# A change to a kernel

A Trainium2 kernel in raw Bass. Each change is traced through the code before it is run; then its result is given, and at the end why.

## The inputs

From the reference program:

~~~python
D_MODEL = 1024
BATCH = 1
SEQ = 1024
DEPTH = 1
D_MIX = D_MODEL
ATTN_WIDTH = D_MIX // 2
CONV_WIDTH = D_MIX - ATTN_WIDTH
DV = 128
N_ATTN_HEADS = ATTN_WIDTH // DV
DK = DV // 2
ROT_DIM = DK // 4
ROPE_THETA = 500000.0
Q_COLS = N_ATTN_HEADS * 2 * DK
K_COLS = N_ATTN_HEADS * 2 * DK
V_COLS = N_ATTN_HEADS * DV
IN_COLS = Q_COLS + K_COLS + V_COLS + 3 * CONV_WIDTH
CONV_K = 3
Q_BLOCK = 128
NORM_EPS = 1e-6
N_GROUPS = 4
EXPERTS_PER_GROUP = 8
N_EXPERTS = N_GROUPS * EXPERTS_PER_GROUP
TOP_K = 2
D_FF_EXPERT = D_MODEL // 2
MOE_BLOCK = 256
kernel_name = "hymba_diffattn_shortconv_hiermoe"
_drawn_inputs = setup_inputs
def setup_inputs(seed: int = 0) -> dict:
    key = jax.random.key(seed)
    ks = jax.random.split(key, 24)
    f32 = jnp.float32
    def nrm(k, shape, scale):
        return jax.random.normal(k, shape, f32) * scale
    def gain(k, shape):
        return 1.0 + 0.02 * jax.random.normal(k, shape, f32)
    x = jax.random.normal(ks[0], (BATCH, SEQ, D_MODEL), f32)
    offsets = jax.random.randint(ks[1], (BATCH, 1), 0, 1024, dtype=jnp.int32)
    positions = (offsets + jnp.arange(SEQ, dtype=jnp.int32)[None, :]).astype(jnp.int32)
    return {
        "x": x,
        "positions": positions,
        "attn_norm_gain": gain(ks[2], (DEPTH, D_MODEL)),
        "w_in": nrm(ks[3], (DEPTH, D_MODEL, IN_COLS), D_MODEL ** -0.5),
        "q_norm_gain": gain(ks[4], (DEPTH, DK)),
        "k_norm_gain": gain(ks[5], (DEPTH, DK)),
        "lambda_q1": nrm(ks[6], (DEPTH, DK), 0.1),
        "lambda_k1": nrm(ks[7], (DEPTH, DK), 0.1),
        "lambda_q2": nrm(ks[8], (DEPTH, DK), 0.1),
        "lambda_k2": nrm(ks[9], (DEPTH, DK), 0.1),
        "subln_gain": gain(ks[10], (DEPTH, DV)),
        "conv_w": nrm(ks[11], (DEPTH, CONV_K, CONV_WIDTH), CONV_K ** -0.5),
        "conv_out_gain": gain(ks[12], (DEPTH, CONV_WIDTH)),
        "w_out": nrm(ks[13], (DEPTH, D_MIX, D_MODEL), D_MIX ** -0.5),
        "ffn_norm_gain": gain(ks[14], (DEPTH, D_MODEL)),
        "w_group_router": nrm(ks[15], (DEPTH, D_MODEL, N_GROUPS), D_MODEL ** -0.5),
        "w_expert_router": nrm(ks[16], (DEPTH, N_GROUPS, D_MODEL, EXPERTS_PER_GROUP), D_MODEL ** -0.5),
        "w_gate": nrm(ks[17], (DEPTH, N_EXPERTS, D_MODEL, D_FF_EXPERT), D_MODEL ** -0.5),
        "w_up": nrm(ks[18], (DEPTH, N_EXPERTS, D_MODEL, D_FF_EXPERT), D_MODEL ** -0.5),
        "w_down": nrm(ks[19], (DEPTH, N_EXPERTS, D_FF_EXPERT, D_MODEL), D_FF_EXPERT ** -0.5),
    }
def setup_inputs(seed=0):
    import zlib
    import numpy as np
    out = dict(_drawn_inputs(seed))
    spreads = {}
    factors = {'q_norm_gain': 3.172,
     'k_norm_gain': 3.496,
     'lambda_q1': 2.882,
     'lambda_k2': 6.07,
     'subln_gain': 11.991,
     'conv_out_gain': 10.747,
     'ffn_norm_gain': 6.108}
    for name, (base, spread) in spreads.items():
        noise = np.random.default_rng([zlib.crc32(name.encode()), seed]).standard_normal(out[name].shape)
        drawn = base * np.exp(spread * noise) if base else spread * noise
        out[name] = __import__('jax').numpy.asarray(drawn.astype(out[name].dtype))
    for name, factor in factors.items():
        out[name] = (out[name] * factor).astype(out[name].dtype)
    return out
~~~

## The kernel

This version passes the check below. Parts that the changes do not touch are left out, as marked.

~~~python
from contextlib import ExitStack
import concourse.bass as bass
from concourse import mybir
F32 = mybir.dt.float32
F32R = mybir.dt.float32r
BF16 = mybir.dt.bfloat16
U32 = mybir.dt.uint32
I32 = mybir.dt.int32
ALU = mybir.AluOpType
ACT = mybir.ActivationFunctionType
AX = mybir.AxisListType
P = 128
T = 1024
D = 1024
# ... lines 15 to 31 left out
E = GROUPS * PER_GROUP
FF = 512
FC = FF // P
# ... lines 35 to 38 left out
SLOTS = 96
# ... lines 40 to 44 left out
RING = 15
HI = 4
# ... lines 47 to 74 left out
def layer_kernel(nc, x, positions, attn_norm_gain, w_in, q_norm_gain, k_norm_gain, lambda_q1,
# ... lines 76 to 78 left out
    with ctx:
# ... lines 80 to 85 left out
        ps = ctx.enter_context(nc.psum_tensor("banks", [P, 8, 512], F32))
# ... lines 87 to 184 left out
        hid = [at(f"hid{b}", 180 + 2 * b, [SLOTS, FC, P]) for b in range(2)]
        hidT_hi = [at(f"hidT_hi{b}", 184 + 1.5 * b, [P, FC, SLOTS], F32R) for b in range(2)]
        hidT_lo = [at(f"hidT_lo{b}", 187 + 1.5 * b, [P, FC, SLOTS], F32R) for b in range(2)]
        silu = at("silu", 190, [SLOTS, FF])
        y_sb = [at(f"y_sb{b}", 192 + 4 * b, [SLOTS, D]) for b in range(2)]
# ... lines 190 to 192 left out
        spare_hT = at("spare_hT", 171, [P, FC, SLOTS])
# ... lines 194 to 226 left out
        def load_part(eng, e, q, buffer, done):
# ... lines 228 to 231 left out
            else:
                rows_of = w_down[0, bass.ds(e, 1)].rearrange("a (p c) n -> p (a c) n", c=FC)
# ... lines 234 to 241 left out
        s.ps, s.ident, s.ident_b, s.causal_b, s.before_b, s.ones_b = ps, ident, ident_b, causal_b, before_b, ones_b
# ... lines 243 to 274 left out
        s.w_spare, s.y_sb, s.hidT_hi, s.rT_hi, s.silu = w_spare, y_sb, hidT_hi, rT_hi, silu
        s.hidT_lo, s.rT_lo, s.hid, s.spare_xT = hidT_lo, rT_lo, hid, spare_xT
# ... lines 277 to 280 left out
def front(nc, sem, s, later, spare):
    ps = s.ps
# ... lines 283 to 449 left out
    with nc.Block() as block:
# ... lines 451 to 675 left out
        def _(act):
# ... lines 677 to 681 left out
            def round_x(t):
                act.wait_ge(xn_turned, t + 1)
                act.copy(tile_of(s.xT_hi, t).rearrange("p (a c) q -> p a c q", a=2),
# ... lines 685 to 701 left out
            def take_projection(p):
# ... lines 703 to 708 left out
                act.copy(v_of(t, h), ps[:, p % 2, 256:384]).then_inc(v_copied, 1)
            def round_k(p):
                h, t = head_tile(p)
                act.wait_ge(k_turned, p + 1)
                act.copy(k_of(t, h), ps[:, 6 + p % 2, 0:256].rearrange("p (m q) -> p m q", m=2)).then_inc(k_hi_ready, 1)
            def copy_c(n):
# ... lines 715 to 718 left out
                act.copy(s.c_sb[:], ps[:, 2 + n % 2, :]).then_inc(c_copied, 1)
            def round_qt(g):
                act.wait_ge(q_turned, g + 1)
                act.copy(s.qt_hi[g % 2][:], ps[:, 5, 256:512].rearrange("p (m q) -> p m q", m=2)).then_inc(qt_hi_ready, 1)
# ... lines 723 to 728 left out
            def copy_maps(g, part):
# ... lines 730 to 734 left out
                act.copy(s.mapsT[:, 4 * part:4 * part + n, :], ps[:, 4, 0:n * P].rearrange("p (k q) -> p k q", q=P)).then_inc(
# ... lines 736 to 749 left out
            def round_mc(i):
# ... lines 751 to 754 left out
                act.copy(s.mc_hi[:], s.mixC[:, :, t * P:(t + 1) * P]).then_inc(mc_hi_ready, 1)
# ... lines 756 to 771 left out
            def copy_hnT(i, part):
# ... lines 773 to 775 left out
                act.copy(s.hnT[:, 4 * part:4 * part + 4, :], ps[:, h_bank(i, part), :].rearrange("p (c q) -> p c q", q=P)).then_inc(hnT_copied, 1)
# ... lines 777 to 793 left out
            def split_hi(i):
                act.wait_ge(s.loaded[i], s.landed(i))
                act.copy(s.w_hi[i][:], s.raw[i][:]).then_inc(s.hi_ready, 1)
# ... lines 797 to 839 left out
            for g in range(SLOTS_2):
# ... lines 841 to 863 left out
                for k in chunks_at(g):
                    act.wait_ge(wo_in[0], 16)
                    act.copy(s.wo_hi[:, wo_at(k), :], s.wo_raw[:, wo_at(k), :]).then_inc(wo_hi_ready, 1)
# ... lines 867 to 1261 left out
        def _(pe):
# ... lines 1263 to 1270 left out
            def project(p):
                h, t = head_tile(p)
                hi, lo = tile_of(s.xT_hi, t), tile_of(s.xT_lo, t)
# ... lines 1274 to 1278 left out
                for c in range(KC):
                    if t == 0:
                        pe.wait_ge(q_lo_ready, KC * h + c + 1)
                    pe.matmul(o, hi[:, c, :], s.q_hi[:, c, :], start=(c == 0), stop=False)
                    pe.matmul(o, hi[:, c, :], s.q_lo[:, c, :], start=False, stop=False)
                    ins = pe.matmul(o, lo[:, c, :], s.q_hi[:, c, :], start=False, stop=(c == KC - 1))
# ... lines 1285 to 1390 left out
            def multiply_out(i, q):
# ... lines 1392 to 1410 left out
                for k in range(4):
# ... lines 1412 to 1414 left out
                    hi = s.mc_hi[:, k, :] if q < 2 else s.ma_hi[i % 2][:, k, :]
                    lo = s.mc_lo[:, k, :] if q < 2 else s.ma_lo[i % 2][:, k, :]
                    pe.matmul(o, hi, s.wo_hi[:, kk, cols], start=(q < 2 and k == 0), stop=False)
                    pe.matmul(o, hi, s.wo_lo[:, kk, cols], start=False, stop=False)
                    ins = pe.matmul(o, lo, s.wo_hi[:, kk, cols], start=False, stop=(q >= 2 and k == 3))
# ... lines 1420 to 1574 left out
    x.entry = place(s.at, large, "entry_s", [P, TOP_K * NT, 2, SPARE])
    x.in_slot = place(s.at, large, "in_slot_s", [P, TOP_K * NT, SLOTS])
    x.passed = place(s.at, large, "passed", [P, SPARE, E])
    x.which = place(s.at, large, "which", [P, TOP_K * NT, E])
    x.beyond = place(s.at, large, "beyond", [P, TOP_K * NT, MORE])
    return x
def spare_count(dve, do, s, x):
    mul, add = ALU.mult, ALU.add
    row = lambda a, k, m: a.unsqueeze(1).to_broadcast([P, k, m])
    col = lambda a, k, m: a.unsqueeze(2).to_broadcast([P, k, m])
    do(dve.tensor_tensor(x.over[:], col(s.cnt[:], E, MORE), row(s.full[:], E, MORE), ALU.is_gt))
    do(dve.reduce_sum(x.extra[:], x.over[:], axis=AX.X))
    do(dve.memset(x.ones_e[:], 1.0))
    do(dve.tensor_tensor_scan(x.ends[:], x.ones_e[:], x.extra[:], 0.0, mul, add))
    do(dve.tensor_copy(s.spare_n[:], x.ends[:, E - 1:E]))
def spare_places(dve, do, s, x):
    mul, add, sub = ALU.mult, ALU.add, ALU.subtract
    row = lambda a, k, m: a.unsqueeze(1).to_broadcast([P, k, m])
    col = lambda a, k, m: a.unsqueeze(2).to_broadcast([P, k, m])
    do(dve.tensor_tensor(x.starts[:], x.ends[:], x.extra[:], sub))
    do(dve.tensor_tensor(x.passed[:], row(x.ends[:], SPARE, E), col(s.iota_b[:], SPARE, E), ALU.is_le))
    do(dve.reduce_sum(x.spare_f[:], x.passed[:], axis=AX.X))
    do(dve.tensor_scalar(s.spare_e[:], x.spare_f[:], E - 1.0, None, ALU.min))
def spare_choices(dve, do, s, x):
    n = TOP_K * NT
    mul, add = ALU.mult, ALU.add
    flat = lambda a: a.rearrange("p k t -> p (k t)")
    row = lambda a, k, m: a.unsqueeze(1).to_broadcast([P, k, m])
    col = lambda a, k, m: a.unsqueeze(2).to_broadcast([P, k, m])
    do(dve.tensor_tensor(x.which[:], s.hot[:].rearrange("p k t e -> p (k t) e"), row(x.starts[:], n, E), mul))
    do(dve.reduce_sum(x.first[:], x.which[:], axis=AX.X))
    do(dve.tensor_tensor(x.beyond[:], col(flat(s.slot[:]), n, MORE), row(s.full[:], n, MORE), ALU.is_ge))
    do(dve.reduce_sum(x.nth[:], x.beyond[:], axis=AX.X))
    do(dve.scalar_tensor_tensor(flat(s.slot[:]), x.nth[:], -float(SLOTS), flat(s.slot[:]), mul, add))
    do(dve.tensor_scalar(x.later[:], x.nth[:], 1.0, None, ALU.min))
    do(dve.tensor_tensor(x.first[:], x.first[:], x.nth[:], add))
    do(dve.tensor_tensor(x.first[:], x.first[:], x.later[:], mul))
    do(dve.tensor_scalar(x.first[:], x.first[:], -1.0, None, add))
def spare_parts(dve, do, s, x):
    n = TOP_K * NT
    eq, mul = ALU.is_equal, ALU.mult
    flat = lambda a: a.rearrange("p k t -> p (k t)")
    col = lambda a, k, m: a.unsqueeze(2).to_broadcast([P, k, m])
    do(dve.tensor_tensor(x.in_slot[:], col(flat(s.slot[:]), n, SLOTS), s.iota_r[:].unsqueeze(1).to_broadcast([P, n, SLOTS]), eq))
    do(dve.tensor_tensor(x.in_block[:], col(x.first[:], n, SPARE), s.iota_b[:].unsqueeze(1).to_broadcast([P, n, SPARE]), eq))
    for k in range(TOP_K):
        part = slice(k * NT, (k + 1) * NT)
        do(dve.tensor_tensor(x.entry[:, part, 0, :], x.in_block[:, part, :], col(s.tok[:], NT, SPARE), mul))
    do(dve.tensor_tensor(x.entry[:, :, 1, :], x.in_block[:], col(flat(s.weight[:]), n, SPARE), mul))
def spare_columns(dve, do, s, x):
    do(dve.tensor_copy(x.table_f[:], s.ps[0:SLOTS, 3, 0:2 * SPARE].rearrange("p (a b) -> p a b", a=2)))
    do(dve.tensor_scalar(s.table_i[:, E:], x.table_f[:, 0, :], float(NO_TOKEN), None, ALU.add))
    do(dve.tensor_copy(s.table_w[:, E:], x.table_f[:, 1, :]))
def experts(nc, sem, s):
    ps = s.ps
    rows_in = s.rows_in
    scattered = sem("scattered")
    rows_turned = [sem(f"rows_turned{n}") for n in range(2)]
    rT_hi_ready = sem("rT_hi_ready")
    rT_lo_ready = sem("rT_lo_ready")
    silu_ready = sem("silu_ready")
    hid_ready = sem("hid_ready")
    hid_turned = sem("hid_turned")
    hT_hi_ready = sem("hT_hi_ready")
    hT_lo_ready = sem("hT_lo_ready")
    y_ready = sem("y_ready")
    spare_steps = sem("spare_steps")
    spare_counted = sem("spare_counted")
    sp_tab = spare_rooms(s)
    AHEAD = 2
    SPARE_TURN, SPARE_STEPS = 6, 5
    def tile_of(t, p):
        return PLACE.get((t, p) if p < 4 else (t - 1, p))
    def half(n):
        return slice(n * KC // 2, (n + 1) * KC // 2)
    def rows_bank(e, n):
        return 5 if e == 0 and n == 1 else 4
    def turned_rows(e, n):
        return ps[:, rows_bank(e, n), :].rearrange("p (c q) -> p c q", q=P)[:, :, 0:SLOTS]
    def turned_hid():
# ... lines 1655 to 1660 stand in the diff
            s.load_tile(sp, i)
    def gpsimd(pool):
        last_row = pool.to_reg(T - 1)
        def gather(e):
            pool.wait_ge(rows_turned[1], e - 1)
            pool.indirect_dma_start(
                out=s.rows[e % 2][:].rearrange("p c q -> p (c q)"), out_offset=None, in_=s.xn2_rows,
                in_offset=bass.IndirectOffsetOnAxis(ap=s.table_i[:, e:e + 1], axis=0),
                bounds_check=last_row, oob_is_err=False).then_inc(rows_in[e % 2], 16)
        def scatter(e):
            pool.wait_ge(y_ready, e + 1 if e < E - 1 else e + 2)
            if e >= 1:
                pool.wait_ge(scattered, e * 16)
            pool.indirect_dma_start(
                out=s.out_rows, out_offset=bass.IndirectOffsetOnAxis(ap=s.table_i[:, e:e + 1], axis=0),
                in_=s.y_sb[e % 2][:], in_offset=None, bounds_check=last_row, oob_is_err=False,
                compute_op=ALU.add).then_inc(scattered, 16)
        for e in range(E):
            if e + 2 < E:
                gather(e + 2)
            if e >= 2:
                scatter(e - 2)
        for e in range(E - 2, E):
            scatter(e)
    def scalar(act):
        def split_hi(i):
            if i >= HI:
                act.wait_ge(s.loaded[i % RING], s.landed(i))
                act.wait_ge(s.used, i - HI + 1)
                act.copy(s.w_hi[i % HI][:], s.raw[i % RING][:]).then_inc(s.hi_ready, 1)
        def round_rows(e, n):
            act.wait_ge(rows_turned[n], e + 1)
            act.copy(s.rT_hi[e % 2][:, half(n), :], turned_rows(e, n)).then_inc(rT_hi_ready, 1)
        def activate(e):
            act.wait_ge(s.used, PLACE[e, 2] + 1)
            act.activation(s.silu[:], ps[0:SLOTS, gate_banks(e), :], ACT.Silu).then_inc(silu_ready, 1)
        def round_hid(e):
            act.wait_ge(hid_turned, e + 1)
            act.copy(s.hidT_hi[e % 2][:], turned_hid()).then_inc(hT_hi_ready, 1)
        def copy_y(e):
            act.wait_ge(s.used, PLACE[e, 5] + 1)
            if e >= 2:
                act.wait_ge(scattered, (e - 1) * 16)
            act.copy(s.y_sb[e % 2][:].rearrange("p (a n) -> p a n", a=2), ps[0:SLOTS, 2:4, :]).then_inc(y_ready, 1)
        round_rows(0, 0)
        round_rows(0, 1)
        for t in range(E):
            for p in range(6):
                i = tile_of(t, p)
                if i is not None:
                    split_hi(i)
                if p == 0 and 1 <= t:
                    round_rows(t, 1)
                    activate(t - 1)
                if p == 3 and t + 1 < E:
                    round_rows(t + 1, 0)
                if p == 2 and t >= 2:
                    copy_y(t - 2)
                if p == 3 and 1 <= t:
                    round_hid(t - 1)
        split_hi(tile_of(E, 4))
        activate(E - 1)
        split_hi(tile_of(E, 5))
        round_hid(E - 1)
# ... lines 1725 to 1731 stand in the diff
            if i >= AHEAD:
                dve.wait_ge(s.hi_ready, i + 1)
                dve.tensor_tensor(s.w_lo[i % RING][:], s.raw[i % RING][:], s.w_hi[i % HI][:].bitcast(F32),
                                  ALU.subtract).then_inc(s.lo_ready, 1)
        def low_rows(e, n):
            dve.wait_ge(rT_hi_ready, 2 * e + n + 1)
            dve.tensor_tensor(s.rT_lo[e % 2][:, half(n), :], turned_rows(e, n), s.rT_hi[e % 2][:, half(n), :].bitcast(F32),
                              ALU.subtract).then_inc(rT_lo_ready, 1)
        def hidden(e):
            dve.wait_ge(silu_ready, e + 1)
            dve.wait_ge(s.used, PLACE[e, 3] + 1)
            dve.scalar_tensor_tensor(s.hid[e % 2][:].rearrange("s c p -> s p c"),
                                     s.silu[:].rearrange("s (p c) -> s p c", c=FC), s.table_w[:, e:e + 1],
                                     ps[0:SLOTS, gate_banks(e) + 1, :].rearrange("s (p c) -> s p c", c=FC),
                                     ALU.mult, ALU.mult).then_inc(hid_ready, 1)
        def low_hid(e):
            dve.wait_ge(hT_hi_ready, e + 1)
            dve.tensor_tensor(s.hidT_lo[e % 2][:], turned_hid(), s.hidT_hi[e % 2][:].bitcast(F32),
                              ALU.subtract).then_inc(hT_lo_ready, 1)
        for t in range(E):
            for p in range(6):
                i = tile_of(t, p)
                if t == 0 and p == 0:
                    low_rows(0, 0)
                    low_rows(0, 1)
                if i is not None:
                    split_lo(i)
                if p == 0 and 1 <= t < E:
                    low_rows(t, 1)
                if p == 1 and 1 <= t <= E:
                    hidden(t - 1)
                if p == 3 and t + 1 < E:
                    low_rows(t + 1, 0)
                if p == 3 and 1 <= t <= E:
                    low_hid(t - 1)
# ... lines 1767 to 1779 stand in the diff
                pe.wait_ge(rows_in[e % 2], (e // 2 + 1) * 16)
            if e >= 1:
                pe.wait_ge(rT_lo_ready, 2 * e + n)
            for c in range(KC // 2):
                ins = pe.transpose(ps[:, rows_bank(e, n), c * P:c * P + SLOTS], s.rows[e % 2][:, n * KC // 2 + c, :], s.ident[0:SLOTS, 0:SLOTS])
            ins.then_inc(rows_turned[n], 1)
        def turn_hid(e):
            pe.wait_ge(hid_ready, e + 1)
            pe.wait_ge(rT_lo_ready, 2)
            if e >= 1:
                pe.wait_ge(hT_lo_ready, e)
            for c in range(FC):
                ins = pe.transpose(ps[:, 5, c * P:c * P + SLOTS], s.hid[e % 2][:, c, :], s.ident[0:SLOTS, 0:SLOTS])
            ins.then_inc(hid_turned, 1)
        def gate_up(e, q):
            i = PLACE[e, q]
            if q == 0:
                pe.wait_ge(rT_lo_ready, 2 * e + 1)
            if q == 2:
                pe.wait_ge(rT_lo_ready, 2 * e + 2)
            pe.wait_ge(s.lo_ready, i + 1)
            hi = s.w_hi[i % HI][:].rearrange("p (c n) -> p c n", c=4)
            lo = s.w_lo[i % RING][:].rearrange("p (c n) -> p c n", c=4)
            o = ps[0:SLOTS, gate_banks(e) + q % 2, :]
            for c4 in range(4):
                c = 4 * (q // 2) + c4
                pe.matmul(o, s.rT_hi[e % 2][:, c, :], hi[:, c4, :], start=(c == 0), stop=False)
                pe.matmul(o, s.rT_hi[e % 2][:, c, :], lo[:, c4, :], start=False, stop=False)
                ins = pe.matmul(o, s.rT_lo[e % 2][:, c, :], hi[:, c4, :], start=False, stop=(c == KC - 1))
            ins.then_inc(s.used, 1)
        def down(e, q):
# ... lines 1811 to 1817 stand in the diff
            lo = s.w_lo[i % RING][:].rearrange("p (c n) -> p c n", c=2)
# ... lines 1819 to 1829 stand in the diff
        for t in range(E + 1):
            if t < E:
                gate_up(t, 0)
            if t + 1 < E:
                turn_rows(t + 1, 0)
            if t < E:
                gate_up(t, 1)
            if 1 <= t < E:
                turn_hid(t - 1)
            if t < E:
                gate_up(t, 2)
                gate_up(t, 3)
            if t + 1 < E:
                turn_rows(t + 1, 1)
            if t >= 1:
                down(t - 1, 4)
                if t == E - 1:
                    turn_hid(t)
                down(t - 1, 5)
    x = sp_tab
    x.scattered, x.y_ready, x.counted = scattered, y_ready, spare_counted
    x.steps, x.steps_done = spare_steps, SPARE_STEPS
    x.sync, x.gpsimd, x.scalar, x.vector, x.tensor = sync, gpsimd, scalar, vector, tensor
    return x
def spare_blocks(nc, sem, s, x):
    ps = s.ps
    spare_idx = sem("spare_idx")
    spare_rows = sem("spare_rows")
    spare_loaded = [sem(f"spare_loaded{k}") for k in range(3)]
    spare_turned = sem("spare_turned")
    spare_xT_ready = sem("spare_xT_ready")
    spare_gated = sem("spare_gated")
    spare_silu = sem("spare_silu")
    spare_hid = sem("spare_hid")
    spare_hid_turned = sem("spare_hid_turned")
    spare_hT_ready = sem("spare_hT_ready")
    spare_down = sem("spare_down")
    spare_y = sem("spare_y")
    spare_waited = sem("spare_waited")
    spare_known = sem("spare_known")
    def each(eng, body, first=None):
        eng.wait_ge(x.counted, 1)
        n = eng.value_load(s.spare_n[0:1, 0:1], min_val=0, max_val=SPARE)
        with eng.If(n > 0):
            if first is not None:
                first()
            with eng.Fori(0, SPARE) as i:
                with eng.If(n > i):
                    body(i)
            eng.nop()
        eng.nop()
    def before_done(eng, i):
        eng.wait_ge(x.scattered, i * 16 + E * 16)
    def sync(sp):
        def body(i):
            before_done(sp, i)
            e = sp.value_load(s.spare_e[0:1, bass.ds(i, 1)], min_val=0, max_val=E - 1)
            for q in range(6):
                s.load_part(sp, e, q, s.raw[q], spare_loaded[q // 2])
        def known():
            sp.wait_ge(spare_known, 1)
        each(sp, body, known)
    def gpsimd(pool):
        last_row = pool.to_reg(T - 1)
        def body(i):
            pool.wait_ge(spare_idx, i * 2 + 1)
            pool.sem_inc(spare_waited, 1)
            pool.indirect_dma_start(
                out=s.rows[0][:].rearrange("p c q -> p (c q)"), out_offset=None, in_=s.xn2_rows,
                in_offset=bass.IndirectOffsetOnAxis(ap=s.idx_spare[:, 0:1], axis=0),
                bounds_check=last_row, oob_is_err=False).then_inc(spare_rows, 16)
            pool.wait_ge(spare_y, i + 1)
            pool.sem_inc(spare_waited, 1)
            pool.indirect_dma_start(
                out=s.out_rows, out_offset=bass.IndirectOffsetOnAxis(ap=s.idx_spare[:, 0:1], axis=0),
                in_=s.y_sb[0][:], in_offset=None, bounds_check=last_row, oob_is_err=False,
                compute_op=ALU.add).then_inc(x.scattered, 16)
            before_done(pool, i + 1)
        each(pool, body)
    def scalar(act):
# ... lines 1910 to 1913 left out
    def vector(dve):
# ... lines 1915 to 1925 left out
        def body(i):
# ... lines 1927 to 1934 left out
            dve.scalar_tensor_tensor(s.hid[0][:].rearrange("s c p -> s p c"),
                                     s.silu[:].rearrange("s (p c) -> s p c", c=FC), s.w_spare[:],
                                     ps[0:SLOTS, 1, :].rearrange("s (p c) -> s p c", c=FC),
# ... lines 1938 to 1941 left out
            dve.tensor_copy(s.y_sb[0][:].rearrange("p (a n) -> p a n", a=2), ps[0:SLOTS, 2:4, :]).then_inc(spare_y, 1)
        each(dve, body, tables)
    def tensor(pe):
        def body(i):
# ... lines 1946 to 1957 left out
            for c in range(FC):
# ... lines 1959 to 1961 left out
            for c in range(FC):
                pe.wait_ge(spare_loaded[2], i * 32 + 32)
                w = s.raw[4 + c // 2][:].rearrange("p (c n) -> p c n", c=2)
                for n in range(2):
                    ins = pe.matmul(ps[0:SLOTS, 2 + n, :], s.spare_hT[:, c, :], w[:, c % 2, n * 512:(n + 1) * 512],
                                    start=(c == 0), stop=(c == FC - 1))
# ... lines 1968 to 1997 left out
~~~

## The check

Each version is built for the chip and then run in the instruction-level simulator with its race detector on. The run must end, and the outputs must be finite and agree with the reference within bounds. A version can fail by a data race, a semaphore race, a deadlock, NaN or inf, wrong values, a read of memory that it has not written, or a refusal by the build. The simulator fills memory that was never written with NaN and refuses most reads of bytes that still belong to an earlier tile.

## Change 1, to the kernel above

~~~diff
--- before.py
+++ after.py
@@ -1655,6 +1655,8 @@
         return ps[:, 5, :].rearrange("p (c q) -> p c q", q=P)[:, :, 0:SLOTS]
     def gate_banks(e):
         return 6 * (e % 2)
+    def down_bank(e):
+        return gate_banks(E - 2) if e == E - 1 else 2
     def sync(sp):
         for i in range(RING, len(ORDER)):
             sp.wait_ge(s.used, i - RING + 1)
@@ -1725,7 +1727,7 @@
         copy_y(E - 2)
         act.wait_ge(s.used, PLACE[E - 1, 5] + 1)
         act.wait_ge(scattered, (E - 2) * 16)
-        act.copy(s.y_sb[(E - 1) % 2][:, 0:512], ps[0:SLOTS, 2, :]).then_inc(y_ready, 1)
+        act.copy(s.y_sb[(E - 1) % 2][:, 0:512], ps[0:SLOTS, down_bank(E - 1), :]).then_inc(y_ready, 1)
     def vector(dve):
         own = Order(dve, spare_steps)
         def split_lo(i):
@@ -1767,13 +1769,13 @@
                 if p == 2 and t == SPARE_TURN:
                     spare_count(dve, own.then, s, sp_tab)
                     dve.sem_inc(spare_counted, 1)
+        hidden(E - 1)
         split_lo(tile_of(E, 4))
-        hidden(E - 1)
+        low_hid(E - 1)
         split_lo(tile_of(E, 5))
-        low_hid(E - 1)
         dve.wait_ge(s.used, PLACE[E - 1, 5] + 1)
         dve.wait_ge(scattered, (E - 2) * 16)
-        dve.tensor_copy(s.y_sb[(E - 1) % 2][:, 512:1024], ps[0:SLOTS, 3, :]).then_inc(y_ready, 1)
+        dve.tensor_copy(s.y_sb[(E - 1) % 2][:, 512:1024], ps[0:SLOTS, down_bank(E - 1) + 1, :]).then_inc(y_ready, 1)
     def tensor(pe):
         def turn_rows(e, n):
             if n == 0:
@@ -1811,7 +1813,9 @@
             i = PLACE[e, q]
             if q == 4:
                 pe.wait_ge(hT_lo_ready, e + 1)
-                if e >= 1:
+                if e == E - 1:
+                    pe.wait_ge(hid_ready, e)
+                elif e >= 1:
                     pe.wait_ge(y_ready, e)
             pe.wait_ge(s.lo_ready, i + 1)
             hi = s.w_hi[i % HI][:].rearrange("p (c n) -> p c n", c=2)
@@ -1819,11 +1823,11 @@
             for c2 in range(2):
                 c = 2 * (q - 4) + c2
                 for n in range(2):
-                    pe.matmul(ps[0:SLOTS, 2 + n, :], s.hidT_hi[e % 2][:, c, :], hi[:, c2, n * 512:(n + 1) * 512], start=(c == 0), stop=False)
+                    pe.matmul(ps[0:SLOTS, down_bank(e) + n, :], s.hidT_hi[e % 2][:, c, :], hi[:, c2, n * 512:(n + 1) * 512], start=(c == 0), stop=False)
                 for n in range(2):
-                    pe.matmul(ps[0:SLOTS, 2 + n, :], s.hidT_hi[e % 2][:, c, :], lo[:, c2, n * 512:(n + 1) * 512], start=False, stop=False)
+                    pe.matmul(ps[0:SLOTS, down_bank(e) + n, :], s.hidT_hi[e % 2][:, c, :], lo[:, c2, n * 512:(n + 1) * 512], start=False, stop=False)
                 for n in range(2):
-                    ins = pe.matmul(ps[0:SLOTS, 2 + n, :], s.hidT_lo[e % 2][:, c, :], hi[:, c2, n * 512:(n + 1) * 512], start=False, stop=(c == FC - 1))
+                    ins = pe.matmul(ps[0:SLOTS, down_bank(e) + n, :], s.hidT_lo[e % 2][:, c, :], hi[:, c2, n * 512:(n + 1) * 512], start=False, stop=(c == FC - 1))
             ins.then_inc(s.used, 1)
         turn_rows(0, 0)
         turn_rows(0, 1)
~~~

### Trace

1. Hunks in order.
 - New `down_bank(e)`: `gate_banks(E - 2)` for the last expert, else 2.
 - Scalar tail: the last half copy into `y_sb` reads `down_bank(E - 1)`, not bank 2, and increments `y_ready`.
 - Vector tail: `hidden(E - 1)` goes before `split_lo(tile_of(E, 4))`, and `low_hid(E - 1)` goes before `split_lo(tile_of(E, 5))`. The last copy reads `down_bank(E - 1) + 1`, not bank 3.
 - `down`: for e = E-1 the wait `y_ready >= e` becomes `hid_ready >= e`.
 - `down`: the three matmul groups write banks `down_bank(e) + n`.

2. Numbers. `N_EXPERTS` gives E = 32. `gate_banks(30)` = 0 and `gate_banks(31)` = 6, so `down_bank(31)` = 0 and down(31) writes banks 0 and 1. All earlier `down` calls keep banks 2 and 3. The output slices are `[96, 512]` fp32, one bank each, and the copies on ScalarE and VectorE may read PSUM. All operands are legal.

3. Can down(31) overwrite banks 0 and 1 while they are still read? Their last writer before it is gate_up(30). Their readers are activate(30) (bank 0) and hidden(30) (bank 1). `pe.wait_ge(hid_ready, e)` with e = 31 needs hidden(0..30). hidden(30) began with `dve.wait_ge(silu_ready, 31)`, so activate(30) had completed too. `hid_ready` is incremented only by hidden, so both reads are covered. gate_up(31) and activate(31) use banks 6 and 7, and the transposes use 4 and 5. The bank move itself is ordered.

4. Accumulation on the new banks: c = 0 with q = 4 carries `start=(c == 0)` in each of banks 0 and 1, and the rest do not. One group per bank is open, so the written bits are cleared correctly. `stop` comes at c = 3. The final readers wait on `s.used >= PLACE[31, 5] + 1` and read banks 0 and 1 respectively, matching the writes.

5. Does the vector reorder make a cycle? Reading the tile order from the PE's loop (ORDER itself is not printed), t = 0 uses tiles 0 to 3 and each later t up to 31 uses 6. So gate_up(31) is 184..187, down(30) is 188 and 189, and down(31) is 190 and 191.
 - ScalarE: `split_hi(190)` waits `used >= 187`, then activate(31) waits `used >= 187`. Neither needs VectorE's tail.
 - VectorE: hidden(31) waits `silu_ready >= 32` and `used >= 188`, both reachable.
 - PE: down(30, 4) needs `lo_ready >= 189`, given by split_lo(188) at t = 31, p = 4, inside the loop. Then turn_hid(31) needs `hid_ready >= 32`.
 - low_hid(31) needs round_hid(31) on ScalarE, which follows split_hi(191) with `used >= 188`, and `hid_turned >= 32` from turn_hid(31). No wait there depends on split_lo(190) or (191).
 - down(31, 4) then needs `lo_ready >= 191`, and down(31, 5) needs 192. Both arrive. No cycle.

6. Do the moved writes hit live bytes? hidden(31) writes `hid[1]`, last read by turn_hid(29), which precedes `used >= 188` on the PE. low_hid(31) writes `hidT_lo[1]`, last read by down(29), tiles 182 and 183, also below 188. split_lo(190) writes `w_lo[10]`, last used by tile 175. The wait `hi_ready >= 191` implies `used >= 187`. These close.

7. The removed wait: `pe.wait_ge(y_ready, 31)` before down(31). It protected banks 2 and 3 from overwriting before copy_y(30) read them, and that purpose is gone. What else rested on it? List the increments of `y_ready`: copy_y(0..30) on ScalarE give 31; ScalarE's last half gives one; VectorE's last half gives one; total 33. The scatter waits are `e + 1` for e < 31, and 33 for e = 31. So scatter(30) waits `y_ready >= 31`.

8. Can VectorE's increment arrive before copy_y(30)'s? VectorE's last copy waits for `used >= PLACE[31, 5] + 1` = 192 and `scattered >= 480`.
 - `scattered >= 480` means scatters 0..29 landed. scatter(29) needed `y_ready >= 30`, so only copy_y(29).
 - `used >= 192` means down(31) completed. It needs `hT_lo_ready >= 32`, through low_hid(31) and round_hid(31). On ScalarE round_hid(31) comes before `copy_y(E - 2)`, so it says nothing of that copy.
 - It also needs `lo_ready >= 192` through split_hi(191), again before copy_y(30) on ScalarE. `hid_ready >= 31` is earlier still.
 No printed edge leads from copy_y(30) to VectorE's last copy. Before the change, down(31, 4) itself waited for `y_ready >= 31`, which only copy_y(30) could complete, and VectorE followed down(31). That edge is gone.

9. Consequence: with copy_y(0..29) done, `y_ready` = 30. If ScalarE is late in copy_y(30), VectorE's increment makes 31, and scatter(30) starts while `y_sb[0]` is being written. So the wait for 31 can be met by either of two unordered increments. In the likely timing down(31) has 24 matmuls of 512 columns, so copy_y(30) usually ends first and the values come out right. The order is nevertheless only by timing. ScalarE's own last increment follows copy_y(30) in its strict FIFO, so it adds no further doubt.

10. Remaining places. scatter(31) waits for 33, which needs every increment. The last writes to `y_sb[1]` wait `scattered >= 480`, covering scatter(29), the earlier reader of that buffer. Spare blocks wait for `scattered >= 512`, which follows scatter(31) and so all reads of banks 0 to 3. PE work for the spare tables in bank 3 is in lines left out; whether it now meets copy_y(30) cannot be judged.

11. Weighing: the bank choice, the accumulation and the reordered tail hold. The fault is the shared `y_ready`: its value 31 no longer belongs to copy_y(30) alone. A detector that works on order should report the semaphore wait first; the data race on `y_sb[0]` is the same fault seen from the memory side and ranks second. Wrong values need an unlikely schedule. The forecast is a semaphore race.

Verdict before the run: it fails with a semaphore race (chance of passing: 9 in 100).

### Result

The version failed with a semaphore race.

~~~text
SemaphoreRace: DVE (I-6371) increments semaphore 132:y_ready from 32 to 33 and is not ordered after Pool (I-1681)'s wait for it >= 31, which can be met by Activation (I-3727) (incremented it to 31) and also by this update: on hardware the wait may pass after either.
~~~

## Trying a fix

Step 8 found it: the message's DVE update of `y_ready` from 32 to 33 is the last vector copy, Pool's wait for 31 is scatter(30), Activation's 31 is copy_y(30). VectorE must wait for 31 itself; restoring the wait in `down` would undo the change.

~~~diff
--- before.py
+++ after.py
@@ -1776,4 +1776,5 @@
         dve.wait_ge(s.used, PLACE[E - 1, 5] + 1)
         dve.wait_ge(scattered, (E - 2) * 16)
+        dve.wait_ge(y_ready, E - 1)
         dve.tensor_copy(s.y_sb[(E - 1) % 2][:, 512:1024], ps[0:SLOTS, down_bank(E - 1) + 1, :]).then_inc(y_ready, 1)
     def tensor(pe):
~~~

Before VectorE's own increment only copy_y(0..30) can make 31, so that increment follows every one that scatter(30) counts. The new wait makes no cycle: copy_y(30) needs `used >= 190` and `scattered >= 464`, neither from VectorE's last copy. Likely spare-table work in bank 3 follows VectorE's tail and so copy_y(30) too. The left-out spare code remains the risk, a small one. Chance of passing: 90 in 100.

The patched version passed the check.

The run confirms that this order satisfies the check; the patched version was not run on a chip. The patch cures the fault and gives up any overlap of VectorE's last copy with copy_y(30). "must wait for 31 itself" is too strong: a separate semaphore for that copy, awaited by scatter(31), whose wait on `y_ready` would then be for 32, would also serve. "would undo the change" is too broad: down(31) would again wait for copy_y(30), but the bank move and vector reorder would remain. The bank 3 remark guessed at left-out lines.

## Why change 1 failed

A wait on a count raised by two engines is safe from a further increment when that increment is ordered after the wait, or after the increments that the wait counted. The checker's message rests on this rule. Before the change, `pe.wait_ge(y_ready, e)` in `down` gave that order by way of `s.used`. On a chip (not run) an early increment would let scatter(30) read `y_sb[0]` before or during copy_y(30)'s write, since engines meet only through semaphores, as the Trainium skill's architecture overview states.

The trace in hindsight. The forecast was right. Step 8 decided it, by showing that no printed edge leads from copy_y(30) to VectorE's last increment; step 7 supplied the counts 31 and 33. In the failing run copy_y(30) did end first, as step 9 expected: VectorE's increment went from 32 to 33. The `y_sb[0]` race ranked second in step 11 is the same fault, and the added wait removes it from the patched version. Step 10's doubt about bank 3 rested on left-out lines; the pass of the patched version shows no complaint there in the simulator, but it does not settle the point for change 1 alone, because the added wait also orders VectorE's later work after copy_y(30). Step 5 inferred the tile order without seeing ORDER.

To carry over. When a wait that guarded a reused buffer is swapped for another, check what else it ordered: for each wait on a counting semaphore, confirm that every increment which the wait does not count is still ordered after that wait, or after the increments that it counts.
